# A change to a kernel

A Trainium2 kernel in Tile. Each change is traced through the code before it is run; then its result is given, and at the end why.

## The inputs

From the reference program:

~~~python
D_MODEL = 2048
BATCH = 1
SEQ = 256
DEPTH = 1
DEC_BATCH = 8
DEC_SEQ = 4
PAST_LEN = 256
PAGE_SIZE = 128
D_RNN = D_MODEL // 2
RNN_BLOCKS = 8
RNN_BLK = D_RNN // RNN_BLOCKS
RNN_CONV = 4
LRU_C = 8.0
HEAD_DIM = 128
D_ATT = D_MODEL // 2
N_HEADS = D_ATT // HEAD_DIM
N_KV = 2
HPG = N_HEADS // N_KV
KV_W = 2 * N_KV * HEAD_DIM
CMP_BLOCK = 32
CMP_STRIDE = 16
SLC_BLOCK = 64
TOPK = 8
WINDOW = 512
WIN_Q_BLOCK = 128
D_FF = 3 * D_MODEL
FFN_CONV = 3
D_IN = 2 * D_RNN + D_ATT + 3 * KV_W + 3 * N_HEADS + 2 * D_MODEL
RMS_EPS = 1e-6
NEG = -1e30
FORCE = 1e9
kernel_name = 'hawk_nsa_convffn_step'
~~~

The reference program's inputs, by name, type and shape:

~~~text
x_prompt: float32 [1, 256, 2048]
x_sample: float32 [8, 4, 2048]
cache_kv_cmp: float32 [1, 20, 128, 2, 2, 128]
cache_kv_slc: float32 [1, 20, 128, 2, 2, 128]
cache_kv_win: float32 [1, 8, 256, 2, 2, 128]
state_rnn_h: float32 [1, 8, 1024]
state_rnn_conv: float32 [1, 8, 3, 1024]
state_ffn_conv: float32 [1, 8, 2, 6144]
page_table: int32 [8, 2]
norm_mix: float32 [1, 2048]
w_in: float32 [1, 2048, 8728]
rnn_conv_w: float32 [1, 4, 1024]
rnn_conv_b: float32 [1, 1024]
rnn_wa: float32 [1, 8, 128, 128]
rnn_ba: float32 [1, 1024]
rnn_wx: float32 [1, 8, 128, 128]
rnn_bx: float32 [1, 1024]
rnn_lambda: float32 [1, 1024]
cmp_w: float32 [1, 2, 32, 128, 128]
cmp_pos: float32 [1, 2, 32, 128]
w_proj_rnn: float32 [1, 1024, 2048]
w_proj_att: float32 [1, 1024, 2048]
w_out: float32 [1, 2048, 2048]
norm_ffn: float32 [1, 2048]
ffn_w_gate: float32 [1, 2048, 6144]
ffn_w_up: float32 [1, 2048, 6144]
ffn_conv_w: float32 [1, 3, 6144]
ffn_conv_b: float32 [1, 6144]
ffn_w_down: float32 [1, 6144, 2048]
norm_final: float32 [2048]
~~~

## The kernel

This version passes the check below. Parts that the changes do not touch are left out, as marked.

~~~python
import math
from contextlib import ExitStack
import numpy as np
import concourse.bass as bass
import concourse.tile as tile
from concourse import mybir
from concourse._compat import with_exitstack
F32 = mybir.dt.float32
F32R = mybir.dt.float32r
BF16 = mybir.dt.bfloat16
I32 = mybir.dt.int32
AF = mybir.ActivationFunctionType
ALU = mybir.AluOpType
AX = mybir.AxisListType
PSUM = bass.MemoryType.PSUM
P = 128
D = 2048
NP = 256
NB = 8
TS = 4
NS = NB * TS
N = NP + NS
KD = D // P
DR = 1024
RB = DR // P
NH = 8
NG = 2
HPG = NH // NG
DFF = 6144
FB = DFF // P
NPOOL = 20
EPS = 1e-6
BIG = 1e30
SC = 1.0 / math.sqrt(P)
RW = 3 + NP + NB * (3 + TS)
RC = RW - 3
FW = 2 + NP + NB * (2 + TS)
FC = FW - 2
RS = 320
SLOPE = [2.0 ** -(h + 1) for h in range(NH)]
V_GM, V_GF, V_GL = 0, 16, 32
V_CW, V_CB, V_BA, V_BX, V_LAM = 48, 80, 88, 96, 104
V_FW, V_FB = 112, 256
V_N = 304
C_ID, C_NDP, C_NDC, C_CM, C_SL = 0, 128, 512, 544, 576
C_NDS, C_NDSC, C_SLR, C_REP, C_MP, C_RM = 584, 872, 1000, 1002, 1130, 1134
C_N = 1142
def constants():
    c = np.zeros((P, C_N), np.float32)
    t = np.arange(P)
    c[:, C_ID:C_ID + P] = np.eye(P)
    for o, t0, n in ((0, 0, 128), (128, 128, 256)):
        d = (t[:, None] + t0) - np.arange(n)[None, :]
        c[:, C_NDP + o:C_NDP + o + n] = np.where(d >= 0, -d, -BIG)
    for tb in range(2):
        n = np.arange(16)
        d = (t[:, None] + tb * 128) - (16 * n + 31)[None, :]
        ok = (d >= 0) & (n < 15)[None, :]
        c[:, C_NDC + 16 * tb:C_NDC + 16 * tb + 16] = np.where(ok, -d, -BIG)
        c[:, C_CM + 16 * tb:C_CM + 16 * tb + 16] = ok
    c[:, C_SL:C_SL + 8] = np.array(SLOPE)[None, :]
    b, p, s = t // 16, (t // 4) % 4, t % 4
    c[:, C_NDS:C_NDS + 256] = -(256 + s[:, None] - np.arange(256)[None, :])
    kb, ks = np.arange(NS) // TS, np.arange(NS) % TS
    ok = (b[:, None] == kb[None, :]) & (ks[None, :] <= s[:, None])
    c[:, C_NDS + 256:C_NDS + 288] = np.where(ok, -(s[:, None] - ks[None, :]), -BIG)
    kb, kn = t // 16, t % 16
    ok = (b[:, None] == kb[None, :]) & (kn < 15)[None, :]
    c[:, C_NDSC:C_NDSC + 128] = np.where(ok, -(256 + s[:, None] - (16 * kn + 31)[None, :]), -BIG)
    for g in range(NG):
        c[:, C_SLR + g] = np.array(SLOPE)[g * HPG + p]
    c[b * TS + s, C_REP + t] = 1.0
    c[t, C_MP + p] = 1.0
    c[t, C_RM + t // 16] = 1.0
    return c
@with_exitstack
def body(ctx, tc, a, o):
    nc = tc.nc
    V, S, G, T = nc.vector, nc.scalar, nc.gpsimd, nc.tensor
    ctx.enter_context(tc.manual_schedule())
    cst = ctx.enter_context(tc.tile_pool(name="cst", bufs=1))
    wt = ctx.enter_context(tc.tile_pool(name="wt", bufs=3))
    hp = ctx.enter_context(tc.tile_pool(name="hp", bufs=1))
    tmp = ctx.enter_context(tc.tile_pool(name="tmp", bufs=2))
    ps = ctx.enter_context(tc.tile_pool(name="ps", bufs=2, space=PSUM))
    def bank(tag, bufs):
        return lambda: ps.tile([P, 512], F32, tag=tag, name="ps_" + tag, bufs=bufs)
    psg, pss, pst, pso, psb = bank("g", 2), bank("s", 2), bank("t", 1), bank("o", 1), bank("b", 2)
    def pool(name, side="left", bufs=1):
        cm = tc.tile_pool(name=name, bufs=bufs, side=side, reuse_waits="tile")
        return cm, cm.__enter__()
    def close(cm):
        cm.__exit__(None, None, None)
    def w_tiles(src, shape=(8, P)):
        raw = wt.tile([P, *shape], F32, tag="raw", name="raw", bufs=4)
        if src is not None:
            nc.sync.dma_start(raw, src)
        return raw
    def w_parts(raw):
        shape = list(raw.shape)
        wh = wt.tile(shape, F32R, tag="wh", name="wh", bufs=3)
        wl = wt.tile(shape, F32R, tag="wl", name="wl", bufs=3)
        return wh, wl
    srcs = [a[w][j, i] for w, js in (("wxr", range(RB)), ("wgr", range(RB)), ("wq", range(NH)), ("wks", range(4)),
                                     ("wkw", range(2))) for j in js for i in range(2)]
    srcs += [a["wcm"][0, lh, k] for lh in range(2) for k in range(2)]
    srcs += [a["wkw"][j, i] for j in (2, 3) for i in range(2)] + [a["wgn"]]
    GN = len(srcs) - 1
    srcs += [a["wcm"][1, lh, k] for lh in range(2) for k in range(2)]
    for w, v in (("wga", "wpr"), ("wgb", "wpa")):
        for j in range(KD):
            srcs += [a[w][j, 0], a[w][j, 1], a[v][j]]
    srcs += [a["wo"][j, i] for j in range(KD) for i in range(2)]
    for hf in range(2):
        for f in range(hf * FB // 2, (hf + 1) * FB // 2):
            srcs += [a["wg"][f, 0], a["wg"][f, 1], a["wu"][f, 0], a["wu"][f, 1]]
        srcs += [a["wd"][hf, j, i] for j in range(KD) for i in range(3)]
    raws, ready, at_ = [], [], [0]
    def load_w():
        i = at_[0]
        at_[0] += 1
        while len(ready) < min(i + 3, len(srcs)):
            while len(raws) < min(len(ready) + 4, len(srcs)):
                src = srcs[len(raws)]
                raws.append(w_tiles(src, src.shape[1:]))
            n = len(ready)
            if n == GN:
                w = wt.tile([P, KD, 64], F32R, tag="wh", name="wg2", bufs=3)
                V.memset(w[:, :, 24:32].bitcast(F32), 0.0)
                ready.append((w[:, :, 0:24], w[:, :, 32:56], w))
            else:
                ready.append(w_parts(raws[n]))
            split(*ready[n][:2], raws[n])
        return ready[i]
    def split(hi, lo, src, eng=V):
        S.activation(hi, src, AF.Copy)
        eng.tensor_sub(lo, src, hi.bitcast(F32))
    def split3(part, src):
        rest = ap.tile([P, 512], F32, tag="rest", name="rest", bufs=2)
        shape = part(0).shape
        r = rest[:, :int(np.prod(shape[1:]))]
        if len(shape) == 3:
            r = r.rearrange("p (a b) -> p a b", b=shape[2])
        elif len(shape) == 4:
            r = r.rearrange("p (a b c) -> p a b c", b=shape[2], c=shape[3])
        S.activation(part(0), src, AF.Copy)
        yield r
        S.activation(part(1), r, AF.Copy)
        V.tensor_sub(part(2), r, part(1))
    def mm3(out, wh, wl, xh, xl, first, last):
        T.matmul(out, wh, xh, start=first, stop=False)
        T.matmul(out, wh, xl, start=False, stop=False)
        T.matmul(out, wl, xh, start=False, stop=last)
    def unit(out, n, xh, xl):
        for i in range(n):
            wh, wl = load_w()
            for k in range(8):
                kk = 8 * i + k
                mm3(out, wh[:, k], wl[:, k], xh[:, kk], xl[:, kk], kk == 0, kk == 8 * n - 1)
            if i < n - 1:
                yield
    late = []
    def run(gens, side=None):
        n = 0
        for g in gens:
            old, late[:] = late[:], []
            for _ in g:
                for f in old:
                    f()
                old, late[:] = late[:], []
                for f in (side or {}).get(n, ()):
                    f()
                n += 1
            late[:] = old + late
    vec = cst.tile([P, V_N], F32, name="vec")
    cs = cst.tile([P, C_N], F32, name="cs")
    ones = cst.tile([P, P], F32, name="ones")
    V.memset(ones, 1.0)
    mhalf = cst.tile([P, 4], F32, name="mhalf")
    V.memset(mhalf, -0.5)
    warm = tmp.tile([P, 4], F32, tag="rt", name="warm", bufs=1)
    ident = cs[:, C_ID:C_ID + P]
    def vcol(c, j):
        return vec[:, c + j:c + j + 1]
    def rows(pool, k, name, off, tag=None):
        t = pool.tile([P, k, RS], F32R, tag=tag or name, name=name)
        return t[:, :, off:off + N]
    hh = rows(hp, KD, "hh", 0)
    gap = hp.tile([P, 48], F32, tag="gap", name="gap")
    hl = rows(hp, KD, "hl", 8)
    def norm_in(x, gcol, hi, lo):
        S.activation(hi, x, AF.Copy, scale=gcol)
        V.scalar_tensor_tensor(lo, x, gcol, hi.bitcast(F32), op0=ALU.mult, op1=ALU.subtract)
    def squares(acc, x, first):
        if first:
            G.tensor_mul(acc[:, :N], x, x)
        else:
            sq = tmp.tile([P, N], F32, tag="sx", name="sq", bufs=2)
            G.tensor_mul(sq, x, x)
            G.tensor_add(acc[:, :N], acc[:, :N], sq)
    def new_acc():
        acc = tmp.tile([P, 384], F32, tag="cv", name="acc")
        V.memset(acc[:, N:], 0.0)
        return acc
    def rms_sum(q, acc, first, last):
        for tb in range(3):
            T.matmul(q[:, tb:tb + 1], acc[:, tb * P:(tb + 1) * P], ones[:, 0:1], start=first and tb == 0, stop=last,
                     skip_group_check=True)
    def rms_root(q):
        ms = tmp.tile([P, 4], F32, tag="ms", name="ms", bufs=1)
        V.tensor_scalar(ms[:, :3], q[:, :3], 1.0 / D, EPS, op0=ALU.mult, op1=ALU.add)
        rt = tmp.tile([P, 4], F32, tag="rt", name="rt", bufs=1)
        G.tensor_tensor(rt[:, :3], ms[:, :3], mhalf[:, :3], op=ALU.pow)
        return rt
    def rms_bcast(rt):
        q = pss()
        for tb in range(3):
            n = min(P, N - tb * P)
            T.matmul(q[:, tb * P:tb * P + n], rt[:, tb:tb + 1].to_broadcast([P, P]), ident[:, :n], start=True, stop=True)
        return q
    def rms_rows(q):
        rb = tmp.tile([P, N], F32, tag="rb", name="rb", bufs=1)
        S.activation(rb, q[:, :N], AF.Copy)
        return rb
    def wake(q, n):
        for _ in range(n):
            T.matmul(q[:, :P], ones, ones, start=True, stop=True)
    zcm, zp = pool("zp")
    q_sb = zp.tile([P, NH, N], F32, name="q_sb")
    xcm, xp = pool("xp", side="right")
    acc = new_acc()
    acc2 = q_sb[:, 0:2]
# ... lines 233 to 235 left out
    def x_load(c):
        xc = xp.tile([P, 2, N], F32, tag="xc", name="xc", bufs=3)
        raw = w_tiles(None)
        for k0, k1 in ((0, 1), (1, 2)) if c < 2 else ((0, 2),):
            nc.sync.dma_start(xc[:, k0:k1], a["x"][:, 2 * c + k0:2 * c + k1])
            (nc.sync if c + k0 else nc.scalar).dma_start(raw[:, 4 * k0:4 * k1], a["wkc"][c][:, 4 * k0:4 * k1])
        if c == 5:
            nc.sync.dma_start(vec[:, KD:], a["vec"][:, KD:])
            nc.sync.dma_start(cs, a["cst"])
        return xc, raw
    def x_squares(c, xc):
        i = 0 if c == 0 else 2 + 2 * (c % 2)
        sq = q_sb[:, i:i + 2]
        S.activation(sq, xc, AF.Square)
        return sq
    prev = None
    for c in range(8):
        xc, raw = x_load(c)
        if c == 0:
            S.activation(warm, mhalf, AF.Copy)
        wh, wl = w_parts(raw)
        for k2 in range(2):
            k = 2 * c + k2
            if c == 0:
                w4 = slice(4 * k2, 4 * k2 + 4)
                V.tensor_copy(wh[:, w4], raw[:, w4])
                norm_in(xc[:, k2], vcol(V_GM, k), hh[:, k], hl[:, k])
                V.tensor_sub(wl[:, w4], raw[:, w4], wh[:, w4].bitcast(F32))
                continue
            norm_in(xc[:, k2], vcol(V_GM, k), hh[:, k], hl[:, k])
            if c == 1:
                w4 = slice(4 * k2, 4 * k2 + 4)
                split(wh[:, w4], wl[:, w4], raw[:, w4])
            elif k2 == 0:
                split(wh, wl, raw)
        if prev is not None and c > 1:
            V.tensor_add(acc2, acc2, prev)
        prev = x_squares(c, xc)
        for k2 in range(2):
            k = 2 * c + k2
            if c == 0:
                for n, (w, x) in enumerate(((wh, hh), (wh, hl), (wl, hh))):
                    for j in range(4):
                        T.matmul(kz[j][:, :N], w[:, 4 * k2 + j], x[:, k], start=k == 0 and n == 0, stop=False)
            else:
                for j in range(4):
                    mm3(kz[j][:, :N], wh[:, 4 * k2 + j], wl[:, 4 * k2 + j], hh[:, k], hl[:, k], False, k == KD - 1)
    close(xcm)
    ycm, yp = pool("yp")
    kcm, kp = pool("kp", side="right")
    kv = [(yp if i else kp).tile([P, 4, N], F32, name=f"kv{i}") for i in range(3)]
    gt = yp.tile([56, N], F32, name="gt")
    kc = [yp.tile([P, NG, 9, 16], F32, name=f"kc{c}") for c in range(2)]
    yh = yp.tile([P, RB, N], F32R, name="yh")
    yl = yp.tile([P, RB, N], F32R, name="yl")
    rcm, rp = pool("rp", side="right")
    xr = rp.tile([P, RB, RW], F32, name="xr")
    gr = rp.tile([P, RB, N], F32, name="gr")
    st = rp.tile([P, RB, NB, 3], F32, name="st")
    h0 = rp.tile([P, RB, NB], F32, name="h0")
    A = rp.tile([P, RB, RW], F32, name="A")
    B = rp.tile([P, RB, RW], F32, name="B")
    C = rp.tile([P, RB, RW], F32, name="C")
    orn = rp.tile([P, RB, 36], F32, name="orn")
    nc.sync.dma_start(st, a["rcs"])
    nc.sync.dma_start(h0, a["rh0"])
    rb = None
    def samp(t):
        return t[:, :, 3 + NP:].rearrange("p k (b t) -> p k b t", t=3 + TS)
    def ptok(t):
        return t.rearrange("p (b t) -> p b t", t=TS)
# ... lines 307 to 310 left out
    def xr_out(j, q):
        V.tensor_mul(xr[:, j, 3:3 + NP], q[:, :NP], rb[:, :NP])
        V.tensor_mul(xs[:, j, :, 3:], ptok(q[:, NP:N]), ptok(rb[:, NP:]))
    qx = [psg(), psg()]
    lam = vec[:, V_LAM:V_LAM + 8]
    lt = [rp.tile([P, 8], F32, name=f"lt{i}") for i in range(6)]
    sp4 = rp.tile([P, 8], F32, name="sp4")
    mone = rp.tile([P, 1], F32, name="mone")
    V.memset(mone, -1.0)
    def r_lam0():
        V.tensor_scalar(lt[0], lam, -1.0, None, op0=ALU.mult)
        V.tensor_tensor(lt[1], lam, lt[0], op=ALU.min)
        S.activation(lt[2], lt[1], AF.Exp)
    def r_lam1():
        V.tensor_scalar(lt[3], lt[2], 2.0, None, op0=ALU.add)
        V.reciprocal(lt[3], lt[3])
        V.tensor_mul(lt[3], lt[3], lt[2])
        V.tensor_mul(lt[4], lt[3], lt[3])
        V.tensor_scalar(lt[5], lt[4], 1.0 / 19.0, None, op0=ALU.mult)
        for n in (17, 15, 13, 11, 9, 7, 5, 3):
            V.scalar_tensor_tensor(lt[5], lt[5], 1.0 / n, lt[4], op0=ALU.add, op1=ALU.mult)
        V.scalar_tensor_tensor(lt[5], lt[5], 1.0, lt[3], op0=ALU.add, op1=ALU.mult)
        V.tensor_scalar(lt[0], lt[0], 0.0, 4.0, op0=ALU.max, op1=ALU.mult)
        V.scalar_tensor_tensor(sp4, lt[5], 8.0, lt[0], op0=ALU.mult, op1=ALU.add)
# ... lines 335 to 355 left out
    pt_i = cst.tile([1, 2 * NB], I32, name="pt_i")
    nc.sync.dma_start(pt_i, a["pt"])
    pages = []
    def page(i):
        return bass.ds(pages[i], 1)
    def unit_xr(j):
        q = psg()
        yield from unit(q[:, :N], 2, hh, hl)
        xr_out(j, q)
        yield
    def unit_gr(j):
        q = psg()
        yield from unit(q[:, :N], 2, hh, hl)
        V.tensor_mul(gr[:, j], q[:, :N], rb)
        yield
    def unit_q(j):
        q = psg()
        yield from unit(q[:, :N], 2, hh, hl)
        V.scalar_tensor_tensor(q_sb[:, j], q[:, :N], SC / SLOPE[j], rb, op0=ALU.mult, op1=ALU.mult)
        yield
    def unit_kv(br, j):
        q = psg()
        yield from unit(q[:, :N], 2, hh, hl)
        V.tensor_mul(kv[br][:, j], q[:, :N], rb)
        if j == 3:
            nc.gpsimd.dma_start(o[f"kv{br}"], kv[br])
        yield
    cvs = {}
    def r_conv0(j):
        cv = tmp.tile([P, RC], F32, tag="cv", name="cv")
        S.activation(cv, xr[:, j, 3:3 + RC], AF.Identity, scale=vcol(V_CW + 24, j), bias=vcol(V_CB, j))
        wab = rp.tile([P, 2, P], F32, tag="wab", name="wab", bufs=2)
        nc.gpsimd.dma_start(wab, a["wab"][j])
        cvs[j] = cv, wab
    def r_conv1(j):
        cv = cvs[j][0]
        for w in range(3):
            V.scalar_tensor_tensor(cv, xr[:, j, w:w + RC], vcol(V_CW + 8 * w, j), cv, op0=ALU.mult, op1=ALU.add)
    def r_parts(j):
        cv, wab = cvs[j]
        cvp = [rp.tile([P, RC], F32R, tag=f"cv{i}", name=f"cv{i}", bufs=2) for i in range(2)]
        wp = [rp.tile([P, 2, P], F32R, tag=f"wab{i}", name=f"wab{i}", bufs=2) for i in range(2)]
        split(*cvp, cv, G)
        split(*wp, wab, G)
        cvs[j] = cv, wp, cvp
    def r_gate0(j):
        cv, wp, cvp = cvs[j]
        q = pss(), pss()
        for i in range(2):
            mm3(q[i][:, :RC], wp[0][:, i], wp[1][:, i], *cvp, True, True)
        cvs[j] = cv, *q
    def r_gate1(j):
        cv, pr, pi = cvs[j]
        S.activation(A[:, j, :RC], pr[:, :RC], AF.Sigmoid, bias=vcol(V_BA, j))
        S.activation(C[:, j, :RC], pi[:, :RC], AF.Sigmoid, bias=vcol(V_BX, j))
        S.activation(A[:, j, :RC], A[:, j, :RC], AF.Tanh, scale=sp4[:, j:j + 1])
        G.tensor_mul(C[:, j, :RC], C[:, j, :RC], cv)
        G.tensor_scalar(B[:, j, :RC], A[:, j, :RC], 1.0, None, op0=ALU.add)
    def r_gate2(j):
        V.reciprocal(B[:, j, :RC], B[:, j, :RC])
    def r_gate3(j):
        S.activation(B[:, j, :RC], B[:, j, :RC], AF.Identity, scale=2.0, bias=mone)
    def r_sqrt(j):
        S.activation(A[:, j:j + 2, :RC], A[:, j:j + 2, :RC], AF.Sqrt)
    def r_gelu(j):
        S.activation(gr[:, j:j + 2], gr[:, j:j + 2], AF.Gelu_apprx_tanh)
    def r_scan0(j):
        V.scalar_tensor_tensor(A[:, j, :RC], B[:, j, :RC], 1.0, A[:, j, :RC], op0=ALU.add, op1=ALU.mult)
        V.tensor_mul(A[:, j, :RC], A[:, j, :RC], C[:, j, :RC])
    def r_scan1(j):
        V.tensor_tensor_scan(C[:, j, :NP], B[:, j, :NP], A[:, j, :NP], 0.0, op0=ALU.mult, op1=ALU.add)
    def r_samples():
        for t in range(TS):
            pv = h0 if t == 0 else samp(C)[:, :, :, t - 1]
            V.tensor_mul(samp(C)[:, :, :, t], samp(B)[:, :, :, t], pv)
            V.tensor_add(samp(C)[:, :, :, t], samp(C)[:, :, :, t], samp(A)[:, :, :, t])
        G.tensor_copy(orn[:, :, 0:1], C[:, :, NP - 1:NP])
        G.tensor_copy(orn[:, :, 1:9], samp(C)[:, :, :, TS - 1])
        G.tensor_copy(orn[:, :, 9:12], xr[:, :, NP:NP + 3])
        for j in range(RB):
            G.tensor_copy(orn[:, j, 12:36].rearrange("p (b t) -> p b t", t=3), xs[:, j, :, TS:TS + 3])
        nc.gpsimd.dma_start(o["rnn"], orn)
    def r_out0(j):
        y = gr[:, j]
        V.tensor_mul(y[:, :NP], C[:, j, :NP], y[:, :NP])
        V.tensor_mul(ptok(y[:, NP:]), samp(C)[:, j, :, 0:TS], ptok(y[:, NP:]))
    def r_out1(j):
        split(yh[:, j], yl[:, j], gr[:, j])
    side = {}
    def at(n, f, *args):
        side.setdefault(n, []).append(lambda: f(*args))
    for j in range(RB):
        for i, f in ((0, r_conv0), (1, r_conv1), (2, r_parts), (3, r_gate0), (4, r_gate1), (6, r_gate2), (7, r_gate3)):
# ... lines 449 to 457 left out
    at(37, r_samples)
    run([unit_xr(j) for j in range(2, RB)] + [unit_gr(j) for j in range(RB)] + [unit_q(j) for j in range(NH)], side)
    close(rcm)
    ccm, cp = pool("cp", side="right")
    zero = cp.tile([P, 2], F32R, name="zero")
    V.memset(zero.bitcast(F32), 0.0)
    pos = cp.tile([P, 2, 32], F32, name="pos")
    nc.gpsimd.dma_start(pos, a["pos"])
    def cmp_load(c, b):
        if not pages:
            pages.extend(nc.sync.value_load(pt_i[0:1, i:i + 1], min_val=0, max_val=NPOOL - 1) for i in range(2 * NB))
        sg = cp.tile([P, 2, 16, 16], F32, tag="sg", name="sg", bufs=8)
        for pg in range(2):
            nc.sync.dma_start(sg[:, pg], a["cmp"][page(2 * b + pg), c].rearrange("o p l n -> (o p) l n"))
        sgs[c, b] = sg
    sgs, chs = {}, {}
    def cmp_rows(t, b):
        return t[:, :, 2:290].rearrange("p l (a x s) -> p a l x s", a=2, s=9)[:, :, :, :, b]
    def cmp_prompt(t, g):
        return t[:, :, 2:290].rearrange("p l (n g s) -> p l n g s", g=2, s=9)[:, :, :, g, 8]
    def cmp_tiles(c, lh):
        ch = cp.tile([P, 8, 292], F32R, tag="ch", name="ch", bufs=2)
        cl = cp.tile([P, 8, 292], F32R, tag="cl", name="cl", bufs=2)
        l0 = 8 * lh
        for g in range(NG):
            split(cmp_prompt(ch, g), cmp_prompt(cl, g),
                  kv[0][:, c * 2 + g, :NP].rearrange("p (n l) -> p l n", l=16)[:, l0:l0 + 8, :])
        for k in range(2):
            for g in range(2):
                split(ch[:, :, 290 * k + g], cl[:, :, 290 * k + g], pos[:, c, 16 * k + l0:16 * k + l0 + 8])
        chs[c, lh] = ch, cl
    def cmp_split(c, lh, b):
        (ch, cl), sg = chs[c, lh], sgs[c, b]
        split(cmp_rows(ch, b), cmp_rows(cl, b), sg[:, :, 8 * lh:8 * lh + 8, :])
# ... lines 492 to 507 left out
    def cmp_out(c, pc):
        pb = tmp.tile([P, 2], F32, tag="pb", name="pb")
        V.tensor_copy(pb, pc[:, 0:2])
        V.tensor_add(pb, pc[:, 272:274], pb)
        for g in range(NG):
            V.tensor_scalar(kc[c][:, g, :, 0:15], pc[:, 2:272].rearrange("p (n g s) -> p s n g", s=9, g=2)[:, :, :, g],
                            pb[:, 0:1], None, op0=ALU.add)
    def unit_gn():
        w = load_w()[2]
        q = psg()
        for k in range(KD):
            T.matmul(q[:56, :N], w[:, k, 0:56], hh[:, k], start=k == 0, stop=False)
            T.matmul(q[:56, :N], w[:, k, 0:56], hl[:, k], start=False, stop=k == KD - 1)
        V.tensor_mul(gt, q[:56, :N], rb[:56])
        yield
    V.memset(kc[0], 0.0)
    V.memset(kc[1], 0.0)
    side = {}
    at(0, cmp_tiles, 0, 0)
    at(1, cmp_tiles, 0, 1)
# ... lines 528 to 537 left out
    run([unit_kv(1, j) for j in range(4)] + [unit_kv(2, 0), unit_kv(2, 1), unit_cmp(0), unit_kv(2, 2), unit_kv(2, 3),
                                             unit_gn(), unit_cmp(1)], side)
    close(ccm)
    close(kcm)
    mcm, mp = pool("mp", side="right")
    mA = mp.tile([P, KD, N], F32, name="mA")
    acm, ap = pool("ap")
    def unit_gate(w, j):
        q = psg()
        yield from unit(q[:, :N], 2, hh, hl)
        th = tmp.tile([P, N], F32, tag="th", name="th")
        V.tensor_mul(th, q[:, :N], rb)
        S.activation(th, th, AF.Tanh, scale=0.5)
        return th
    def part_a(j):
        th = yield from unit_gate(a["wga"], j)
        yield
        q = psg()
        yield from unit(q[:, :N], 1, yh, yl)
        V.scalar_tensor_tensor(mA[:, j], th, 1.0, q[:, :N], op0=ALU.add, op1=ALU.mult)
        yield
    gts = ap.tile([P, 3, 24], F32, name="gts")
    gs = ap.tile([P, 6], F32, name="gs")
    def p_gates():
        gq = pst()
        V.memset(gts, 0.0)
        for tb in range(3):
            n = min(P, N - tb * P)
            T.transpose(gq[:n, tb * 64:tb * 64 + 56], gt[:, tb * P:tb * P + n], ident[:56, :56])
        for tb in range(3):
            n = min(P, N - tb * P)
            S.activation(gts[:n, tb], gq[:n, tb * 64:tb * 64 + 24], AF.Copy)
            V.tensor_add(gts[:n, tb], gq[:n, tb * 64 + 32:tb * 64 + 56], gts[:n, tb])
        S.activation(gts, gts, AF.Tanh, scale=0.5)
        V.tensor_scalar(gts, gts, 0.5, 0.5, op0=ALU.mult, op1=ALU.add)
    def p_rows():
        gq = pst()
        T.matmul(gq[:, :24], cs[:NS, C_REP:C_REP + P], gts[:NS, 2], start=True, stop=True)
        so = tmp.tile([P, NB, 16], F32, tag="sx", name="so", bufs=2)
        gsr = so.rearrange("p a b -> p (a b)")[:, :24].rearrange("p (x h) -> p x h", h=HPG)
        V.tensor_mul(gsr, gq[:, :24].rearrange("p (x h) -> p x h", h=HPG),
                     cs[:, C_MP:C_MP + HPG].unsqueeze(1).to_broadcast([P, 6, HPG]))
        V.tensor_reduce(gs, gsr, axis=AX.X, op=ALU.add)
    qs = ap.tile([P, NG, NB, 16], F32, name="qs")
    qr = ap.tile([P, NG, NB, 3, 16], BF16, name="qr")
    def p_queries():
        for g in range(NG):
            V.tensor_copy(qs[:, g].rearrange("p b (h t) -> p b h t", t=TS),
                          q_sb[:, g * HPG:(g + 1) * HPG, NP:].rearrange("p h (b t) -> p b h t", t=TS))
    def p_queries3():
        for g in range(NG):
            for r in split3(lambda x: qr[:, g, :, x], qs[:, g]):
                V.tensor_sub(r, qs[:, g], qr[:, g, :, 0])
    vn = ap.tile([P, 2, NG, 2, P], F32, name="vn")
    vs = ap.tile([NS, 2, NG, P], F32, name="vs")
    def p_values(br, g):
        q = psb()
        for tb in range(2):
            T.transpose(q[:, tb * P:(tb + 1) * P], kv[br][:, 2 + g, tb * P:(tb + 1) * P], ident)
        T.transpose(q[:NS, 256:384], kv[br][:, 2 + g, NP:], ident)
        S.activation(vn[:, br - 1, g], q[:, :256].rearrange("p (b e) -> p b e", b=2), AF.Copy)
        S.activation(vs[:, br - 1, g], q[:NS, 256:384], AF.Copy)
    vcs = ap.tile([P, NG, P], F32, name="vcs")
    vcp = ap.tile([P, NH, P], F32, name="vcp")
    def p_cmp_copy():
        vr = pct[:, :P].rearrange("p (h n) -> p h n", n=16)
        for h in range(NH):
            G.tensor_copy(vr[:, h], kc[1][:, h // HPG, 8])
    def p_cmp_values():
        vr = pct[:, :P].rearrange("p (h n) -> p h n", n=16)
        q = pss()
        for g in range(NG):
            T.transpose(q[:, P + g * P:2 * P + g * P], kc[1][:, g, 0:8].rearrange("p b n -> p (b n)"), ident)
        T.transpose(q[:, 0:P], vr.rearrange("p h n -> p (h n)"), ident)
        rest = ap.tile([P, 512], F32, tag="rest", name="vc", bufs=2)
        S.activation(rest[:, :P], q[:, :P], AF.Copy)
        G.tensor_mul(vcp, rest[:, :P].unsqueeze(1).to_broadcast([P, NH, P]),
                     cs[:, C_RM:C_RM + NH].unsqueeze(2).to_broadcast([P, NH, P]))
        S.activation(vcs, q[:, P:3 * P].rearrange("p (g e) -> p g e", g=2), AF.Copy)
    pcs = ap.tile([P, 2, NH, 16], F32, name="pcs")
    t16 = ap.tile([P, 2, NH], F32, name="t16")
    pct = ap.tile([P, NP], F32, name="pct")
    def p_cmp_score(h0):
        if h0 == 0:
            sx["pc"] = pss()
        for h in range(h0, h0 + 2):
            for tb in range(2):
                T.matmul(sx["pc"][:, tb * 128 + h * 16:tb * 128 + h * 16 + 16], q_sb[:, h, tb * P:(tb + 1) * P],
                         kc[0][:, h // HPG, 8], start=True, stop=True)
    def p_cmp_soft():
        q = sx["pc"]
        for tb in range(2):
            V.tensor_add(pcs[:, tb], q[:, tb * 128:tb * 128 + 128].rearrange("p (h n) -> p h n", n=16),
                         cs[:, C_NDC + 16 * tb:C_NDC + 16 * tb + 16].unsqueeze(1).to_broadcast([P, NH, 16]))
        V.tensor_reduce(t16, pcs, axis=AX.X, op=ALU.max)
        for tb in range(2):
            G.tensor_sub(pcs[:, tb], pcs[:, tb], t16[:, tb].unsqueeze(2).to_broadcast([P, NH, 16]))
            G.tensor_mul(pcs[:, tb], pcs[:, tb], cs[:, C_SL:C_SL + 8].unsqueeze(2).to_broadcast([P, NH, 16]))
    def p_cmp_exp():
        S.activation(pcs, pcs, AF.Exp)
    def p_cmp_mask():
        def rows(tb):
            return cs[:, C_CM + 16 * tb:C_CM + 16 * tb + 16].unsqueeze(1).to_broadcast([P, NH, 16])
        for tb in range(2):
            G.tensor_mul(pcs[:, tb], pcs[:, tb], rows(tb))
    def p_cmp_norm():
        V.tensor_reduce(t16, pcs, axis=AX.X, op=ALU.add)
        V.tensor_scalar(t16, t16, 1e-30, None, op0=ALU.max)
        V.reciprocal(t16, t16)
        V.tensor_mul(t16, t16, gts[:, 0:2, 0:8])
        for tb in range(2):
            G.tensor_mul(pcs[:, tb], pcs[:, tb], t16[:, tb].unsqueeze(2).to_broadcast([P, NH, 16]))
    def p_cmp_turn():
        q = pss()
        for tb in range(2):
            T.transpose(q[:, tb * P:(tb + 1) * P], pcs[:, tb].rearrange("p h n -> p (h n)"), ident)
        S.activation(pct, q[:, :NP], AF.Copy)
    def soft0(key, sp, segs, nd, scale, gates):
        pr = ap.tile([P, 384], F32, tag="pr", name="pr", bufs=5)
        both = ap.tile([P, 4], F32, tag="mx", name="mx", bufs=5)
        mx, sm = both[:, 0:2], both[:, 2:4]
        for i, (s0, s1) in enumerate(segs):
            V.tensor_tensor_reduce(pr[:, s0:s1], sp[:, s0:s1], nd[:, s0:s1], 1.0, -3e38, op0=ALU.add, op1=ALU.max,
                                   accum_out=mx[:, i:i + 1])
        V.tensor_scalar(mx[:, :len(segs)], mx[:, :len(segs)], scale, -1.0, op0=ALU.mult, op1=ALU.mult)
        sx[key] = pr, mx, sm, segs, scale, gates
    def soft1(key):
        pr, mx, sm, segs, scale, gates = sx[key]
        for i, (s0, s1) in enumerate(segs):
            S.activation(pr[:, s0:s1], pr[:, s0:s1], AF.Exp, scale=scale, bias=mx[:, i:i + 1], accum_out=sm[:, i:i + 1])
    def soft2(key):
        pr, mx, sm, segs, scale, gates = sx[key]
        n = len(segs)
        V.tensor_scalar(sm[:, :n], sm[:, :n], 1e-30, None, op0=ALU.max)
        V.reciprocal(sm[:, :n], sm[:, :n])
        V.tensor_mul(sm[:, :n], sm[:, :n], gates)
    def soft3(key):
        pr, mx, sm, segs, scale, gates = sx[key]
        for i, (s0, s1) in enumerate(segs):
            S.activation(pr[:, s0:s1], pr[:, s0:s1], AF.Copy, scale=sm[:, i:i + 1])
    sx, pts, heads, pTs = {}, {}, {}, {}
    def h_score(h, br):
        g = h // HPG
        sp = pss()
        kT = kv[br][:, g]
        T.matmul(sp[:, 0:128], q_sb[:, h, 0:P], kT[:, 0:P], start=True, stop=True)
        T.matmul(sp[:, 128:384], q_sb[:, h, P:NP], kT[:, 0:NP], start=True, stop=True)
        soft0((h, br), sp, ((0, 128), (128, 384)), cs[:, C_NDP:C_NDP + 384], SLOPE[h], gts[:, 0:2, br * 8 + h])
    def h_turn(h, br):
        q = pst()
        for i in range(3):
            T.transpose(q[:, i * P:(i + 1) * P], sx[h, br][0][:, i * P:(i + 1) * P], ident)
        pTs[h, br] = ap.tile([P, 384], F32, tag="pT", name="pT", bufs=2)
        S.activation(pTs[h, br], q[:, :384], AF.Copy)
    def h_value(h, br):
        g = h // HPG
        if br == 1:
            heads[h] = pso()
        ot, pT = heads[h], pTs[h, br]
        T.matmul(ot[:, :NP], vn[:, br - 1, g, 0], pT[:, 0:NP], start=br == 1, stop=False)
        T.matmul(ot[:, P:NP], vn[:, br - 1, g, 1], pT[:, NP:384], start=False, stop=False)
        if br == 2:
            T.matmul(ot[:, :NP], vcp[:, h], pct, start=False, stop=True)
            S.activation(q_sb[:, h, :NP], ot[:, :NP], AF.Copy)
    def kslc(t, b):
        for pg in range(2):
            nc.sync.dma_start(t[:, pg], a["slk"][page(2 * b + pg)].rearrange("o p g t -> (o p) g t"))
    def vslc(t, b):
        for pg in range(2):
            nc.sync.dma_start(t[:, pg], a["slv"][page(2 * b + pg)].rearrange("o p g t -> (o p) g t"))
    def kwin(t, b):
        nc.sync.dma_start(t, a["wik"][b])
    def vwin(t, b):
        nc.sync.dma_start(t, a["wiv"][b])
    def s_load(kind, load, b):
        sx["raw", kind, b] = ap.tile([P, 2, NG, P], F32, tag="kt", name="kt", bufs=2)
        load(sx["raw", kind, b], b)
    def s_parts0(kind, b):
        raw = sx["raw", kind, b]
        k3 = ap.tile([P, 3, 2, NG, P], BF16, tag="k3", name="k3", bufs=3)
        g = split3(lambda x: k3[:, x], raw)
        G.tensor_sub(next(g), raw, k3[:, 0])
        sx[kind, b] = k3, g
    def s_parts1(kind, b):
        k3, g = sx[kind, b]
        for _ in g:
            pass
    def s_key(br, b):
        if b == 3:
            sx["ss"] = ap.tile([P, NG, 2, NB, 16], F32, tag="ss", name="ss")
        if b % 4 == 0:
            sx["s"] = [psb(), psb()]
        k3 = sx[f"k{br}", b][0]
        for g in range(NG):
            sT = sx["s"][g][:, :384].rearrange("p (a b x r) -> p a b x r", a=2, b=4, x=3)
            for pg in range(2):
                for x in range(3):
                    T.matmul(sT[:, pg, b % 4], k3[:, x, pg, g], qr[:, g, b], start=x == 0, stop=x == 2)
        if b % 4 == 3:
            for g in range(NG):
                sT = sx["s"][g][:, :384].rearrange("p (a b x r) -> p a b x r", a=2, b=4, x=3)
                V.tensor_reduce(sx["ss"][:, g, :, b - 3:b + 1], sT.rearrange("p a b x r -> p a b r x"), axis=AX.X,
                                op=ALU.add)
    def s_soft(br, g):
        ss = sx["ss"][:, g].rearrange("p a b r -> p (a b r)")
        sp = pss()
        for pg in range(2):
            T.transpose(sp[:, pg * P:(pg + 1) * P], ss[:, pg * P:(pg + 1) * P], ident)
        T.matmul(sp[:, 256:288], qs[:, g].rearrange("p b r -> p (b r)"), kv[br][:, g, NP:], start=True, stop=True)
        soft0(("p", br, g), sp, ((0, 288),), cs[:, C_NDS:C_NDS + 288], cs[:, C_SLR + g:C_SLR + g + 1],
              gs[:, br * 2 + g:br * 2 + g + 1])
    def s_turn(br, g):
        pr = sx["p", br, g][0]
        q = pss()
        for pg in range(2):
            T.transpose(q[:, pg * P:(pg + 1) * P], pr[:, pg * P:(pg + 1) * P], ident)
        T.transpose(q[:NS, 256:384], pr[:, 256:288], ident)
        pT = ap.tile([P, 2, NB, 3, 16], BF16, tag=f"pTs{br}{g}", name="pTs")
        pN = ap.tile([NS, NB, 16], F32, tag=f"pNs{br}{g}", name="pNs")
        src = q[:, :256].rearrange("p (a b r) -> p a b r", a=2, r=16)
        gen = split3(lambda x: pT[:, :, :, x], src)
        r = next(gen)
        V.tensor_copy(pN, q[:NS, 256:384].rearrange("p (b r) -> p b r", r=16))
        V.tensor_sub(r, src, pT[:, :, :, 0])
        pts[br, g] = (pT, pN, gen)
    def s_turn1(br, g):
        for _ in pts[br, g][2]:
            pass
    def s_cmp_soft(g):
        sp = pss()
        T.matmul(sp[:, :P], qs[:, g].rearrange("p b r -> p (b r)"), kc[0][:, g, 0:8].rearrange("p b n -> p (b n)"),
                 start=True, stop=True)
        soft0(("c", g), sp, ((0, 128),), cs[:, C_NDSC:C_NDSC + P], cs[:, C_SLR + g:C_SLR + g + 1], gs[:, g:g + 1])
    pcT = ap.tile([P, NG, NB, 16], F32, name="pcT")
    def s_cmp_turn():
        qt = pss()
        for g in range(NG):
            T.transpose(qt[:, g * P:(g + 1) * P], sx["c", g][0][:, :P], ident)
        V.tensor_copy(pcT, qt[:, :256].rearrange("p (g b r) -> p g b r", g=2, r=16))
    def s_first():
        sx["o"] = [psb()[:, :384].rearrange("p (b x r) -> p b x r", b=NB, x=3) for _ in range(NG)]
        for g in range(NG):
            ot = sx["o"][g]
            T.matmul(ot[:, :, 0], vcs[:, g], pcT[:, g], start=True, stop=False, skip_group_check=True)
            T.matmul(ot[:, :, 0], vs[:, 0, g], pts[1, g][1], start=False, stop=False, skip_group_check=True)
    def s_first2():
        for g in range(NG):
            T.matmul(sx["o"][g][:, :, 0], vs[:, 1, g], pts[2, g][1], start=False, stop=False, skip_group_check=True)
    def s_value(br, b):
        v3 = sx[f"v{br}", b][0]
        for g in range(NG):
            for pg in range(2):
                for x in range(3):
                    T.matmul(sx["o"][g][:, b], v3[:, x, pg, g], pts[br, g][0][:, pg, b], start=False,
                             stop=br == 2 and pg == 1 and x == 2, skip_group_check=True)
    def s_last():
        for g in range(NG):
            dst = q_sb[:, g * HPG:(g + 1) * HPG, NP:].rearrange("p h (b t) -> p b h t", t=TS)
            so = tmp.tile([P, NB, 16], F32, tag="sx", name="so", bufs=2)
            S.activation(so, sx["o"][g][:, :, 2], AF.Copy)
            V.tensor_add(so, sx["o"][g][:, :, 1], so)
            V.tensor_add(dst, sx["o"][g][:, :, 0].rearrange("p b (h t) -> p b h t", t=TS),
                         so.rearrange("p b (h t) -> p b h t", t=TS))
    side = {}
    at(0, p_queries)
    at(0, p_values, 1, 0)
    at(1, p_values, 1, 1)
    at(0, p_gates)
    at(1, p_queries3)
    at(2, p_values, 2, 0)
    at(3, p_values, 2, 1)
    for i in range(4):
        at(i, p_cmp_score, 2 * i)
    at(3, p_cmp_soft)
    at(3, p_cmp_copy)
    at(4, p_rows)
    at(5, p_cmp_exp)
    at(6, p_cmp_mask)
    at(6, p_cmp_values)
    at(8, p_cmp_norm)
    at(10, p_cmp_turn)
    for br, kind, load, n in ((1, "k1", kslc, 1), (2, "k2", kwin, 11), (1, "v1", vslc, 26), (2, "v2", vwin, 34)):
        for b in range(NB):
            m = n + b + (b // 4 if kind[0] == "k" else 0)
            at(m + 5, s_key if kind[0] == "k" else s_value, br, b)
    for i in range(2 * NH):
        n, h, br = 4 + int(i * 2.5), i // 2, 1 + i % 2
        at(n, h_score, h, br)
        at(n + 1, soft1, (h, br))
        at(n + 2, soft2, (h, br))
        at(n + 3, soft3, (h, br))
        at(n + 5, h_turn, h, br)
        at(n + 6, h_value, h, br)
    for g in range(NG):
        for n, key, first, last in ((15 + 2 * g, ("p", 1, g), (s_soft, 1, g), (s_turn, 1, g)),
                                    (25 + 2 * g, ("p", 2, g), (s_soft, 2, g), (s_turn, 2, g)),
                                    (7 + g, ("c", g), (s_cmp_soft, g), None)):
            at(n, *first)
            at(n + 1, soft1, key)
            at(n + 2, soft2, key)
            at(n + 3, soft3, key)
            if last:
                at(n + 5, *last)
                at(n + 6, s_turn1, *last[1:])
    at(12, s_cmp_turn)
    side.setdefault(30, []).insert(0, s_first)
    side.setdefault(38, []).insert(0, s_first2)
    for br, kind, load, n in ((1, "k1", kslc, 1), (2, "k2", kwin, 11), (1, "v1", vslc, 26), (2, "v2", vwin, 34)):
        for b in range(NB):
            m = n + b + (b // 4 if kind[0] == "k" else 0)
            at(m + 3, s_parts1, kind, b)
            at(m + 2, s_parts0, kind, b)
            at(m + 1, s_load, kind, load, b)
    at(46, s_last)
    run([part_a(j) for j in range(KD)], side)
    close(acm)
    close(ycm)
    fcm, fp = pool("fp", side="right")
    x2 = fp.tile([P, KD, N], F32, name="x2")
    fco = fp.tile([P, FB, 18], F32, name="fco")
    for c in range(4):
        nc.gpsimd.dma_start(x2[:, 4 * c:4 * c + 4], a["x"][:, 4 * c:4 * c + 4])
    fst = fp.tile([P, FB, 2 * NB], F32, name="fst")
    nc.gpsimd.dma_start(fst, a["fst"])
    ucm, up = pool("up")
    mh = rows(up, KD, "mh", 32)
    ml = rows(up, KD, "ml", 24)
    oh = rows(up, NH, "oh", 32)
    ol = rows(up, NH, "ol", 24)
    def o_parts():
        for h in range(NH):
            split(oh[:, h], ol[:, h], q_sb[:, h])
    def part_b(j):
        th = yield from unit_gate(a["wgb"], j)
        yield
        q = psg()
        yield from unit(q[:, :N], 1, oh, ol)
        m = tmp.tile([P, N], F32, tag="sx", name="m", bufs=2)
        V.scalar_tensor_tensor(m, th, 1.0, q[:, :N], op0=ALU.add, op1=ALU.mult)
        G.tensor_add(m, m, mA[:, j])
        late.append(lambda: split(mh[:, j], ml[:, j], m))
        yield
    run([part_b(j) for j in range(KD)], {0: [o_parts]})
    h2h = rows(hp, KD, "h2h", 0, "hh")
    h2l = rows(hp, KD, "h2l", 8, "hl")
    acc = new_acc()
    def unit_o(j):
        q = psg()
        yield from unit(q[:, :N], 2, mh, ml)
        V.scalar_tensor_tensor(x2[:, j], q[:, :N], 0.5, x2[:, j], op0=ALU.mult, op1=ALU.add)
        late.append(lambda: o_next(j))
        yield
    def o_next(j):
        norm_in(x2[:, j], vcol(V_GF, j), h2h[:, j], h2l[:, j])
        squares(acc, x2[:, j], j == 0)
    run([unit_o(j) for j in range(KD)])
    close(ucm)
    close(zcm)
    gcm, gp = pool("gp")
    gh = rows(gp, FB // 2, "gh", 32)
    gl = rows(gp, FB // 2, "gl", 24)
    def ffn_gate(f, qg):
        u = tmp.tile([P, FW], F32, tag="sx", name="u", bufs=2)
# ... lines 901 to 907 left out
        cv = tmp.tile([P, FW], F32, tag="cv", name="cv")
# ... lines 909 to 913 left out
    def ffn_conv(f, u, cv):
        for w in range(2):
            V.scalar_tensor_tensor(cv[:, :FC], u[:, w:w + FC], vcol(V_FW + 48 * w, f), cv[:, :FC], op0=ALU.mult, op1=ALU.add)
        S.activation(cv[:, :FC], cv[:, :FC], AF.Gelu_apprx_tanh)
    def ffn_up(i, qu, cv):
        t = tmp.tile([P, N], F32, tag="th", name="t")
        V.tensor_mul(t, qu[:, :N], rb)
        V.tensor_mul(t[:, :NP], t[:, :NP], cv[:, :NP])
        V.tensor_mul(ptok(t[:, NP:]), ptok(t[:, NP:]), cv[:, 2 + NP:].rearrange("p (b t) -> p b t", t=2 + TS)[:, :, 0:TS])
        late.append(lambda: split(gh[:, i], gl[:, i], t))
    def unit_ffn(f, i):
        qg = psg()
        yield from unit(qg[:, :N], 2, h2h, h2l)
        cv = ffn_gate(f, qg)
        yield
        qu = psg()
        yield from unit(qu[:, :N], 2, h2h, h2l)
        ffn_up(i, qu, cv)
        yield
    def flush():
        for f in late:
            f()
        late.clear()
# ... lines 937 to 955 left out
    def unit_d(hf, j, post):
        q = psg()
        yield from unit(q[:, :N], 3, gh, gl)
        V.tensor_add(x2[:, j], q[:, :N], x2[:, j])
        if post:
            post(j)
        yield
    run([unit_ffn(f, f) for f in range(1, FB // 2)])
    run([unit_d(0, j, None) for j in range(KD)])
    run([unit_ffn(f, f - FB // 2) for f in range(FB // 2, FB)])
    nc.gpsimd.dma_start(o["ffn"], fco)
    acc = new_acc()
    ex = tmp.tile([P, 384], F32, tag="cv", name="ex")
    V.memset(ex[:, N:], 0.0)
    def post(j):
        if j == KD - 1:
            S.activation(ex[:, :N], x2[:, j], AF.Square)
        else:
            squares(acc, x2[:, j], j == 0)
        S.activation(x2[:, j], x2[:, j], AF.Copy, scale=vcol(V_GL, j))
# ... lines 976 to 983 left out
    for n, (eng, j0, j1) in enumerate(((V, 0, 1), (V, 1, 2), (V, 2, 3), (G, 3, 4), (V, 4, 6), (G, 6, 7), (V, 7, 9), (V, 9, 11),
                                       (G, 11, 12), (V, 12, 14), (V, 14, 15), (V, 15, 16))):
        y = x2[:, j0:j1]
        eng.tensor_mul(y, y, (rb if eng is G else q[:, :N]).unsqueeze(1).to_broadcast([P, j1 - j0, N]))
        (nc.sync, nc.scalar)[n % 2].dma_start(o["y"][:, j0:j1], y)
    close(gcm)
    close(fcm)
    close(mcm)
def _ca(v):
    return np.ascontiguousarray(v)
def _blocks(w):
    k, m = w.shape
    return _ca(w.reshape(k // 1024, 8, P, m // P, P).transpose(3, 0, 2, 1, 4))
def _cols(v, n):
    return v.reshape(n, P).T
# ... lines 999 to 1040 left out
OUTS = {
# ... lines 1042 to 1044 left out
def unpack(g):
    y = g["y"].transpose(2, 1, 0).reshape(N, D)
    res = [_ca(y[:NP]).reshape(1, NP, D), _ca(y[NP:]).reshape(NB, TS, D)]
    kv = [g[f"kv{i}"].transpose(2, 1, 0).reshape(N, 2, NG, P) for i in range(3)]
    p = [_ca(k[:NP]).reshape(1, 1, NP, 2, NG, P) for k in kv]
    s = [_ca(k[NP:]).reshape(1, NB, TS, 2, NG, P) for k in kv]
    s[2] = np.concatenate([g["win"].reshape(1, NB, NP - TS, 2, NG, P), s[2]], 2)
    rn = g["rnn"].transpose(2, 1, 0).reshape(36, DR)
    ff = g["ffn"].transpose(2, 1, 0).reshape(18, DFF)
    p += [_ca(rn[0]).reshape(1, 1, DR), _ca(rn[9:12]).reshape(1, 1, 3, DR), _ca(ff[:2]).reshape(1, 1, 2, DFF)]
    s += [_ca(rn[1:9]).reshape(1, NB, DR), _ca(rn[12:]).reshape(1, NB, 3, DR), _ca(ff[2:]).reshape(1, NB, 2, DFF)]
    return tuple(res + p + s)
def kernel(**inputs):
# ... lines 1058 to 1062 left out
    for name, v in packed.items():
        arrays[f"in_{name}_dram"] = v
        a[name] = nc.dram_tensor(f"in_{name}_dram", v.shape, mybir.dt.from_np(v.dtype), kind="ExternalInput").ap()
    for name, shape in OUTS.items():
        o[name] = nc.dram_tensor(f"out_{name}_dram", shape, F32, kind="ExternalOutput").ap()
# ... lines 1068 to 1072 left out
~~~

## The check

Each version is built for the chip and then run in the instruction-level simulator with its race detector on. The run must end, and the outputs must be finite and agree with the reference within bounds. A version can fail by a data race, a semaphore race, a deadlock, NaN or inf, wrong values, a read of memory that it has not written, or a refusal by the build. The simulator fills memory that was never written with NaN and refuses most reads of bytes that still belong to an earlier tile. Tile gives a tile its slot at its first write; tiles of one tag take their slots in the order in which the code first writes them, while other ready work may be reordered; a deadlock over slots is found when the kernel is built.

## Change 1, to the kernel above

~~~diff
--- before.py
+++ after.py
@@ -92,7 +92,7 @@
     def close(cm):
         cm.__exit__(None, None, None)
     def w_tiles(src, shape=(8, P)):
-        raw = wt.tile([P, *shape], F32, tag="raw", name="raw", bufs=4)
+        raw = wt.tile([P, *shape], F32, tag="raw", name="raw", bufs=3)
         if src is not None:
             nc.sync.dma_start(raw, src)
         return raw
@@ -120,7 +120,7 @@
         i = at_[0]
         at_[0] += 1
         while len(ready) < min(i + 3, len(srcs)):
-            while len(raws) < min(len(ready) + 4, len(srcs)):
+            while len(raws) < min(len(ready) + 3, len(srcs)):
                 src = srcs[len(raws)]
                 raws.append(w_tiles(src, src.shape[1:]))
             n = len(ready)
@@ -136,7 +136,7 @@
         S.activation(hi, src, AF.Copy)
         eng.tensor_sub(lo, src, hi.bitcast(F32))
     def split3(part, src):
-        rest = ap.tile([P, 512], F32, tag="rest", name="rest", bufs=2)
+        rest = ap.tile([P, 512], F32, tag="rest", name="rest", bufs=3)
         shape = part(0).shape
         r = rest[:, :int(np.prod(shape[1:]))]
         if len(shape) == 3:
@@ -609,7 +609,7 @@
         for g in range(NG):
             T.transpose(q[:, P + g * P:2 * P + g * P], kc[1][:, g, 0:8].rearrange("p b n -> p (b n)"), ident)
         T.transpose(q[:, 0:P], vr.rearrange("p h n -> p (h n)"), ident)
-        rest = ap.tile([P, 512], F32, tag="rest", name="vc", bufs=2)
+        rest = ap.tile([P, 512], F32, tag="rest", name="vc", bufs=3)
         S.activation(rest[:, :P], q[:, :P], AF.Copy)
         G.tensor_mul(vcp, rest[:, :P].unsqueeze(1).to_broadcast([P, NH, P]),
                      cs[:, C_RM:C_RM + NH].unsqueeze(2).to_broadcast([P, NH, P]))
@@ -653,8 +653,8 @@
             T.transpose(q[:, tb * P:(tb + 1) * P], pcs[:, tb].rearrange("p h n -> p (h n)"), ident)
         S.activation(pct, q[:, :NP], AF.Copy)
     def soft0(key, sp, segs, nd, scale, gates):
-        pr = ap.tile([P, 384], F32, tag="pr", name="pr", bufs=5)
-        both = ap.tile([P, 4], F32, tag="mx", name="mx", bufs=5)
+        pr = ap.tile([P, 384], F32, tag="pr", name="pr", bufs=4)
+        both = ap.tile([P, 4], F32, tag="mx", name="mx", bufs=4)
         mx, sm = both[:, 0:2], both[:, 2:4]
         for i, (s0, s1) in enumerate(segs):
             V.tensor_tensor_reduce(pr[:, s0:s1], sp[:, s0:s1], nd[:, s0:s1], 1.0, -3e38, op0=ALU.add, op1=ALU.max,
@@ -687,7 +687,7 @@
         q = pst()
         for i in range(3):
             T.transpose(q[:, i * P:(i + 1) * P], sx[h, br][0][:, i * P:(i + 1) * P], ident)
-        pTs[h, br] = ap.tile([P, 384], F32, tag="pT", name="pT", bufs=2)
+        pTs[h, br] = ap.tile([P, 384], F32, tag="pT", name="pT", bufs=1)
         S.activation(pTs[h, br], q[:, :384], AF.Copy)
     def h_value(h, br):
         g = h // HPG
@@ -714,7 +714,7 @@
         load(sx["raw", kind, b], b)
     def s_parts0(kind, b):
         raw = sx["raw", kind, b]
-        k3 = ap.tile([P, 3, 2, NG, P], BF16, tag="k3", name="k3", bufs=3)
+        k3 = ap.tile([P, 3, 2, NG, P], BF16, tag="k3", name="k3", bufs=4)
         g = split3(lambda x: k3[:, x], raw)
         G.tensor_sub(next(g), raw, k3[:, 0])
         sx[kind, b] = k3, g
@@ -801,54 +801,56 @@
     side = {}
     at(0, p_queries)
     at(0, p_values, 1, 0)
-    at(1, p_values, 1, 1)
+    at(0, p_values, 1, 1)
     at(0, p_gates)
+    at(0, p_cmp_score, 0)
+    at(0, p_cmp_score, 2)
     at(1, p_queries3)
     at(2, p_values, 2, 0)
-    at(3, p_values, 2, 1)
-    for i in range(4):
-        at(i, p_cmp_score, 2 * i)
+    at(2, p_values, 2, 1)
+    at(2, p_rows)
+    at(2, p_cmp_score, 4)
+    at(2, p_cmp_score, 6)
     at(3, p_cmp_soft)
     at(3, p_cmp_copy)
-    at(4, p_rows)
+    at(4, p_cmp_values)
     at(5, p_cmp_exp)
     at(6, p_cmp_mask)
-    at(6, p_cmp_values)
     at(8, p_cmp_norm)
     at(10, p_cmp_turn)
-    for br, kind, load, n in ((1, "k1", kslc, 1), (2, "k2", kwin, 11), (1, "v1", vslc, 26), (2, "v2", vwin, 34)):
+    samples = ((1, "k1", kslc, 6), (2, "k2", kwin, 14), (1, "v1", vslc, 24), (2, "v2", vwin, 34))
+    for br, kind, load, n in samples:
         for b in range(NB):
-            m = n + b + (b // 4 if kind[0] == "k" else 0)
-            at(m + 5, s_key if kind[0] == "k" else s_value, br, b)
+            at(n + b // 2 * 2 - 2, s_parts1, kind, b)
     for i in range(2 * NH):
-        n, h, br = 4 + int(i * 2.5), i // 2, 1 + i % 2
+        n, h, br = 4 + 2 * (i + i // 4), i // 2, 1 + i % 2
         at(n, h_score, h, br)
         at(n + 1, soft1, (h, br))
         at(n + 2, soft2, (h, br))
         at(n + 3, soft3, (h, br))
-        at(n + 5, h_turn, h, br)
+        at(n + 4, h_turn, h, br)
         at(n + 6, h_value, h, br)
     for g in range(NG):
-        for n, key, first, last in ((15 + 2 * g, ("p", 1, g), (s_soft, 1, g), (s_turn, 1, g)),
-                                    (25 + 2 * g, ("p", 2, g), (s_soft, 2, g), (s_turn, 2, g)),
-                                    (7 + g, ("c", g), (s_cmp_soft, g), None)):
+        for n, key, first, last in ((14 + 2 * g, ("p", 1, g), (s_soft, 1, g), (s_turn, 1, g)),
+                                    (22 + 2 * g, ("p", 2, g), (s_soft, 2, g), (s_turn, 2, g)),
+                                    (6 + 2 * g, ("c", g), (s_cmp_soft, g), None)):
             at(n, *first)
             at(n + 1, soft1, key)
             at(n + 2, soft2, key)
             at(n + 3, soft3, key)
             if last:
-                at(n + 5, *last)
-                at(n + 6, s_turn1, *last[1:])
+                at(n + 4, *last)
+                at(n + 5, s_turn1, *last[1:])
     at(12, s_cmp_turn)
-    side.setdefault(30, []).insert(0, s_first)
-    side.setdefault(38, []).insert(0, s_first2)
-    for br, kind, load, n in ((1, "k1", kslc, 1), (2, "k2", kwin, 11), (1, "v1", vslc, 26), (2, "v2", vwin, 34)):
+    at(24, s_first)
+    at(34, s_first2)
+    for br, kind, load, n in samples:
         for b in range(NB):
-            m = n + b + (b // 4 if kind[0] == "k" else 0)
-            at(m + 3, s_parts1, kind, b)
-            at(m + 2, s_parts0, kind, b)
-            at(m + 1, s_load, kind, load, b)
-    at(46, s_last)
+            m = n + b // 2 * 2
+            at(m, s_key if kind[0] == "k" else s_value, br, b)
+            at(m - 3, s_parts0, kind, b)
+            at(m - 4, s_load, kind, load, b)
+    at(42, s_last)
     run([part_a(j) for j in range(KD)], side)
     close(acm)
     close(ycm)
~~~

### Trace

**Step 1. The diff, hunk by hunk.**
- `w_tiles`: tag "raw" goes from 4 slots to 3.
- `load_w`: raw prefetch goes from `len(ready) + 4` to `+ 3`.
- `split3` and `p_cmp_values`: tag "rest" goes from 2 to 3.
- `soft0`: "pr" and "mx" go from 5 to 4.
- `h_turn`: "pT" goes from 2 to 1.
- `s_parts0`: "k3" goes from 3 to 4.
- The side table: new indices for `p_*`, heads, sample softmaxes, loads, parts, keys, values, `s_first`, `s_first2` and `s_last`. `s_parts1` is now registered early, and `s_first`/`s_first2` are appended rather than inserted at position 0.

**Step 2. Raw slots.** Before `split` of unit n, raws n, n+1 and n+2 exist. First call: raws 0, 1, 2, then split 0; raw 3 takes the slot of raw 0, already read. In the middle, raw n+2 takes the slot of n-1, whose split is emitted. At the end `min(..., len(srcs))` stops it. Does the GN unit differ? It still runs `split(*ready[n][:2], raws[n])`, so its raw is released too. The `x_load` loop consumes each raw in its own iteration. `unit_cmp` is left out, but the raw read sits in `load_w`. Closed.

**Step 3. Space.** A raw slot is 8·128·4 = 4096 B, so wt shrinks by 4096. In ap: rest +2048, pr −1536, mx −32 (a 16-byte tile padded to 32), pT −1536, k3 +3·2·2·128·2 = +3072, net +2016. The total falls by about 2 KiB while ap is open and by 4 KiB elsewhere. No space fault.

**Step 4. How many indices run.** `part_a` yields once inside the two-part gate unit, once after it, and once at the end: 3·16 = 48, indices 0 to 47. The last head i=15 has n = 4+2·(15+3) = 40, and `h_value` at 46. `s_last` is at 42. Nothing is dropped.

**Step 5. Head starts.** n = 4, 6, 8, 10, 14, 16, 18, 20, 24, 26, 28, 30, 34, 36, 38, 40. Turns come at n+4, values at n+6. `soft3` is at n+3, before the turn.

**Step 6. Do four "pr" slots suffice?** Within an index, list order is registration order: an earlier head's turn precedes a later head's score, and the g loop follows.
- 4: H0. 6: H1, C0. 8: H0 turned, H2, C1; four live.
- 10: H1 turned, H3; four live. 12: H2 turned, `s_cmp_turn` frees C0 and C1.
- 14: H3 turned, H4, P1,0. 16: H5, P1,1; four live.
- 18: H4 turned first, H6 makes four, then `s_turn(1,0)`.
- 20: H5 turned, H7, then `s_turn(1,1)`. 22: H6 turned, P2,0.
- 24: H7 turned, H8, P2,1. 26: H9 makes four, then `s_turn(2,0)`.
- 28: H8 turned, H10, `s_turn(2,1)`. Later at most two or three.

Under strict rotation: C1 takes H0's slot at 8, H3 takes H1's at 10, H4 takes C0's at 14, P1,0 takes H2's, H6 takes H4's at 18, H7 takes P1,0's at 20, H10 takes P2,0's at 28. Each former reader is emitted earlier. Closed both ways; "mx" ends earlier, at `soft3`.

**Step 7. One "pT".** `h_turn(i+1)` falls at n(i)+6 or later. At index 10, `h_value(0,1)` is registered for i=0, before `h_turn(0,2)` for i=1. The activation into the new pT waits for matmuls already issued. The single "t" bank is read out by the previous turn's activation, and `p_gates` (0) and `p_rows` (2) precede the first turn at 8. Bank "o" is taken at br 1 and read at br 2 before the next head. No cycle.

**Step 8. Sample pipeline.** k1 b0, b1: load 2, parts0 3, parts1 4, key 6. b2, b3: 4, 5, 6, 8. b6, b7: 8, 9, 10, 12. k2 first pair: 10, 11, 12, 14; last 16, 17, 18, 20. v1: 20, 21, 22, 24 through value 30. v2: 30, 31, 32, 34 through value 40.
- "kt" has 2 slots: the load pair at 4 follows parts0 at 3, and raw is not read in parts1, which uses only `r`. The k1-to-k2 seam is parts0 9, load 10.
- "k3" has 4: pair three is first written at 7, after keys b0, b1 at 6. At 11, k2 b0 takes the slot of k1 b4, read at 10.

**Step 9. "rest" across indices.** Could vc at 4 lock? After index 3 two rests are pending. `p_cmp_values` is registered before `s_parts1`, so vc needs a third slot, and there are three. By rotation: queries3 take 0, 1; b0 2; b1 0; vc 1, last read by queries3. `s_turn` at 18 comes after parts1 of the last k2 pair at 18; its remainder ends at 19. `s_turn(1,1)` at 20 ends at 21 before parts0 of v1. At 26 and 28 parts1 comes first, and `s_turn1` at 27 precedes parts0. Never more than three.

**Step 10. "ss", one slot.** k1 writes it at keys b3 (8) and b7 (12). `s_soft(1,0)` at 14 and `s_soft(1,1)` at 16 read it. k2 b3 at 16 rebinds `sx["ss"]`. Does the read see the new tile? The g loop is registered before the key loop, so `s_soft(1,1)` takes the old tile and its transposes are emitted before the new `tensor_reduce`, which must wait on them. k2 ends at 20; `s_soft(2,*)` are at 22 and 24. Closed.

**Step 11. PSUM tags.** "b": value transposes at 0 and 2 are copied out inside each call; keys hold both banks 6–8, 10–12, 14–16, 18–20; `s_first` takes them at 24 until 42. "s": `sx["pc"]` is held 0 to 3 with all four score calls at 0 and 2, and no other "s" tile is taken meanwhile; later holders end inside their own function. Each bank has a single owner tile.

**Step 12. Accumulation and order in sample output.** Appending `s_first` at 24: is it before `s_value(1,0)`? The value loop is registered after it, so the `start=True` matmul is first. The PSUM page of the Trainium skill says the first matmul clears the bank's bits and later unflagged ones overwrite clear columns, then add; columns x=1, 2 are therefore sound. `s_first2` at 34 likewise precedes `s_value(2,0)`. `pts[1]` is complete at 21, `pts[2]` at 29, `pcT` at 12.

**Step 13. Early moved readers.** `p_rows` at 2 reads `gts` from 0, and `gs` is first used at 8. `p_cmp_values` at 4 reads the copy made at 3; `pct` is overwritten only at 10, and `vcp`/`pct` are read at 12. `qr` is written at 1, read at 6. `vn` for both branches is done at 2, read at 10. `h_value(h,2)` writes `q_sb[:, h, :NP]` after both of that head's scores, and after `p_cmp_score` at 2.

**Step 14. Queues.** A load on the sync queue may hold weight loads behind it, but where it reuses a "kt" slot it waits on `split3`'s first activation and `G.tensor_sub` from an earlier index, which depend on earlier work. Every wait points backward in the listing.

**Step 15. Weighing.** No fault was found. The riskiest access is the vc "rest" tile at index 4 with two remainders open, closed by `bufs=3`; next is `ss` at 16, closed by the registration order. The forecast is that the version passes.

Verdict before the run: it passes the check (chance of passing: 90 in 100).

### Result

The version passed the check.

## Why change 1 passed

A near version deadlocked:

~~~text
DeadlockException: Deadlock detected!
Tile vc_3742 (needed by I-3743, InstActivation from kernel.py::613) is waiting for a slot of tag 'rest' of pool 'ap' (bufs=2); all of that tag's slots are held by rest_3698, rest_3702.
Tile raw_3808 (needed by I-3809, InstDMACopy from kernel.py::97) is waiting for a slot of tag 'raw' (without tag= or offset=, a tile's tag is its name) of pool 'wt' (bufs=3); all of that tag's slots are held by raw_3652, raw_3705, raw_3765.
Tile ps_s_3847 (needed by I-3848, InstMatmult from kernel.py::683) is waiting for a slot of tag 's' of pool 'ps' (bufs=2); all of that tag's slots are held by ps_s_3738, ps_s_3750.
[cut]
~~~

From that version to this one:

~~~diff
--- before.py
+++ after.py
@@ -137,5 +137,5 @@
         eng.tensor_sub(lo, src, hi.bitcast(F32))
     def split3(part, src):
-        rest = ap.tile([P, 512], F32, tag="rest", name="rest", bufs=2)
+        rest = ap.tile([P, 512], F32, tag="rest", name="rest", bufs=3)
         shape = part(0).shape
         r = rest[:, :int(np.prod(shape[1:]))]
@@ -610,5 +610,5 @@
             T.transpose(q[:, P + g * P:2 * P + g * P], kc[1][:, g, 0:8].rearrange("p b n -> p (b n)"), ident)
         T.transpose(q[:, 0:P], vr.rearrange("p h n -> p (h n)"), ident)
-        rest = ap.tile([P, 512], F32, tag="rest", name="vc", bufs=2)
+        rest = ap.tile([P, 512], F32, tag="rest", name="vc", bufs=3)
         S.activation(rest[:, :P], q[:, :P], AF.Copy)
         G.tensor_mul(vcp, rest[:, :P].unsqueeze(1).to_broadcast([P, NH, P]),
@@ -688,5 +688,5 @@
         for i in range(3):
             T.transpose(q[:, i * P:(i + 1) * P], sx[h, br][0][:, i * P:(i + 1) * P], ident)
-        pTs[h, br] = ap.tile([P, 384], F32, tag="pT", name="pT", bufs=2)
+        pTs[h, br] = ap.tile([P, 384], F32, tag="pT", name="pT", bufs=1)
         S.activation(pTs[h, br], q[:, :384], AF.Copy)
     def h_value(h, br):
~~~

The weak point is tag `rest` at index 4. Each `s_parts0` leaves a `split3` generator suspended at `yield r`, and its `rest` tile is still to be read by `s_parts1`. The change works in pairs, so `at(m - 3, s_parts0, kind, b)` opens k1 b0 and b1 at index 3, and `s_parts1` closes them at index 4. Yet `at(4, p_cmp_values)` is registered before the `s_parts1` loop, so the `vc` tile is first written while both remainders are open. It needs a third slot, which `bufs=3` on both allocations of the tag supplies.

The near version had `bufs=2` there. Its message says `vc_3742` waits for tag `rest` while `rest_3698` and `rest_3702` hold all slots; these are likely the b0 and b1 remainders. Their last readers come later in the `manual_schedule()` order, so the wait closes on itself. The waits of `raw_3808` and `ps_s_3847` likely follow from that one.

The rule, that a slot frees only after its holder's last access, here a read, fits the message and the code. In the kernel before the change two slots sufficed: `p_cmp_values` ran at index 6, where only k1 b2's remainder was open, since parts came one sample per index and `s_parts1` was registered before `s_parts0`.

On a chip. No chip run of this version is shown, and a pass in the simulator leaves that open.

The trace in hindsight. The forecast was right. Step 9 decided it: it counted two open remainders plus `vc` at index 4, put `p_cmp_values` ahead of `s_parts1`, and closed on three slots, which is what the near run shows from the other side. The recount agrees on 48 indices, net +2016 bytes in `ap`, four live `pr` tiles at 8, 10, 16, 18 and 26, and the `ss` order at 16. The pass settles the doubts over `pr` at four, `pT` at one, raw at three and `s_first` appended at 24, for the build and the simulator. Step 3's 4096 bytes per raw slot takes the default shape; the `wcm` shape is not printed. `unit_cmp` is left out too.

To carry over. When a reschedule starts split-phase work in pairs, count the suspended tiles of each tag at every index in registration order, including one-off users such as `vc` that share the tag, and compare the peak with `bufs`.
